# A change to a kernel

A Trainium2 kernel in raw Bass. Each change is traced through the code before it is run; then its result is given, and at the end why.

## The inputs

From the reference program:

~~~python
D_MODEL = 1024
BATCH = 1
SEQ = 256
DEPTH = 1
HG_HEADS = 4
HG_KDIM = 128
HG_VDIM = 128
HG_F = HG_HEADS * HG_KDIM
HG_V = HG_HEADS * HG_VDIM
HG_CHUNK = 64
MLA_HEADS = 8
MLA_NOPE = 64
MLA_ROPE = 32
MLA_VDIM = 64
MLA_QK = MLA_NOPE + MLA_ROPE
MLA_Q_RANK = 256
MLA_KV_RANK = 128
ATTN_BLOCK = 128
ROPE_THETA = 10000.0
N_GROUPS = 8
EXPERTS_PER_GROUP = 8
N_EXPERTS = N_GROUPS * EXPERTS_PER_GROUP
TOP_K = 2
D_EXPERT = 256
MOE_BLOCK = 128
PLE_DIM = 256
EPS = 1e-6
IN_WIDTHS = (HG_F, HG_F, HG_F, HG_V, HG_V, MLA_Q_RANK, MLA_KV_RANK, MLA_ROPE, D_MODEL, D_MODEL)
D_IN = HG_F * 3 + HG_V * 2 + MLA_Q_RANK + MLA_KV_RANK + MLA_ROPE + 2 * D_MODEL
GRID_W = 64
CTX_LEN = 256
CONV_W = 1024
CONV_K = 3
N_HEADS = 16
HEAD_DIM = 64
ATTN_W = N_HEADS * HEAD_DIM
WIN_ROWS_MAX = 8
WIN_COLS = 16
ROPE_BASE = 10000.0
N_BRANCH = 2
IN_SIZES = [CONV_W] * 4 + [ATTN_W] * 4 + [D_MODEL] * N_BRANCH
IN_COLS = sum(IN_SIZES)
K_OFF = 4 * CONV_W + ATTN_W
V_END = 4 * CONV_W + 3 * ATTN_W
def setup_inputs(seed=0):
    out = dict(first_inputs(seed))
    for name, value in second_inputs(seed + 1).items():
        if name != "x":
            out[name + "_2"] = value
    return out
def setup_inputs(seed=0):
    import zlib
    import numpy as np
    out = dict(_drawn_inputs(seed))
    spreads = {}
    factors = {'mla_qa_norm': 3.095,
     'mla_kva_norm': 3.132,
     'q_norm': 4.651,
     'k_norm': 4.314,
     'b_rg': 13.382,
     'b_re': 24.449,
     'conv_b_2': 8.0,
     'rpb_2': 31.596,
     'hg_lb': 3.985,
     'ln_ple': 4.85,
     'b_mod_2': 3.412,
     'post_g_2': 3.894}
    for name, (base, spread) in spreads.items():
        noise = np.random.default_rng([zlib.crc32(name.encode()), seed]).standard_normal(out[name].shape)
        drawn = base * np.exp(spread * noise) if base else spread * noise
        out[name] = __import__('jax').numpy.asarray(drawn.astype(out[name].dtype))
    for name, factor in factors.items():
        out[name] = (out[name] * factor).astype(out[name].dtype)
    return out
~~~

## The kernel

This version passes the check below. Parts that the changes do not touch are left out, as marked.

~~~python
from contextlib import ExitStack
import numpy as np
import concourse.bass as bass
from concourse import mybir
F32 = mybir.dt.float32
I32 = mybir.dt.int32
U8 = mybir.dt.uint8
ALU = mybir.AluOpType
ACT = mybir.ActivationFunctionType
AX_X = mybir.AxisListType.X
P = 128
T = 256
TT = T // P
D = 1024
DK = D // P
EPS = 1e-6
GH, GK = 4, 128
F_FLOOR = float(np.exp(-20.0))
MH, NOPE, ROPE, VD = 8, 64, 32, 64
QK = NOPE + ROPE
QR, KVR = 256, 128
NG, EPG = 8, 8
FE = 256
SLOT = 64
ROUNDS = (T - NG) // SLOT + NG
COL_Q, COL_FF, COL_FB, COL_V, COL_OG = 0, 512, 1024, 1536, 2048
COL_CQ, COL_CKV, COL_GA, COL_GB = 2560, 2816, 2976, 4000
H2, HD = 16, 64
# ... lines 29 to 31 left out
LEVELS = [128, 64, 32, 16, 8, "base_fwd", "base_bwd", "diag"]
# ... lines 33 to 35 left out
for _name, _n in (("pre_g_2", 8), ("b_mod_2", 16), ("conv_w_2", 24), ("conv_b_2", 8), ("c_2", 8), ("c_ctx_2", 8),
                  ("ln_mix", 8), ("ln_ple", 8), ("mla_qa_norm", 2), ("mla_kva_norm", 1), ("hg_lb", 16)):
    VEC_ROWS[_name] = (_at, _n)
# ... lines 39 to 45 stand in the diff
NCONST = _at
def constants():
    c = np.zeros((P, NCONST), np.float32)
    def put(name, value):
        a, n = CONST_COLS[name]
        c[:, a:a + n] = value
    i = np.arange(P)
# ... lines 53 to 65 stand in the diff
    d = np.arange(P) % HD
# ... lines 67 to 73 stand in the diff
    inside = (kc[None, :] >= start[:, None]) & (kc[None, :] < start[:, None] + WIN)
    put("winmask", np.where(inside, 0.0, -1e30))
    put("invfreq", 10000.0 ** (-np.arange(16, dtype=np.float32) / np.float32(16)))
    put("iota_slot", np.arange(P) % SLOT)
# ... lines 78 to 90 left out
def build(nc, a, out):
    with ExitStack() as ctx:
        sems = {}
        def S(name):
            if name not in sems:
                sems[name] = ctx.enter_context(nc.semaphore(name))
            return sems[name]
        def sb(name, shape, dt=F32):
            return ctx.enter_context(nc.sbuf_tensor(name, shape, dt))
        ring = sb("ring", [P, RING, 2048])
        X = sb("X", [P, TT, D])
        HN = sb("HN", [P, TT, D])
        HT = sb("HT", [P, DK, T])
# ... lines 104 to 112 left out
        PG = sb("PG", [P, D])
        POSI = sb("POSI", [P, TT], I32)
        SM = sb("SM", [P, 1200])
        RT = sb("RT", [P, 16], I32)
# ... lines 117 to 138 left out
        def const(name):
            at, n = CONST_COLS[name]
            return CST[:, at:at + n]
        def vec(name, k=0, n=1):
            at = VEC_ROWS[name][0] + k
            return VEC[:, at:at + n]
        def over(ap, *shape):
            return ap.to_broadcast([P] + list(shape))
        ident = const("ident")
# ... lines 148 to 152 left out
        GATE = area(7168, 16, T)
# ... lines 154 to 161 left out
        QKM = area(M0 + 3648, 2, TT, MH * QK)
# ... lines 163 to 173 left out
        OTG = area(M0 + 2048, GH, T)
        OTM = area(M0 + 3072, GH, T)
# ... lines 176 to 179 left out
        PTR = area(5632, 2, T)
# ... lines 181 to 195 left out
        PLT = area(10240, DK, T)
        E0 = 3072
        GA = area(E0 + 12304, DK, T)
# ... lines 199 to 207 left out
        RAW = area(E0 + 16400, 2, 512)
# ... lines 209 to 215 left out
        YF = area(E0 + 10256, TT, D)
        MODT = small(16, 2)
        CC = small(DK, 32)
        CSG = small(DK, 2)
        ACOL = small(2, DK)
# ... lines 221 to 231 left out
        MX, NMX, SUM, RSM = small(2, 2), small(2, 2), small(2, 2), small(2, 2)
        NMX2, SUM2, RSM2 = small(4), small(4), small(4)
        GMX, GEXP, GSM, PGR = small(2), small(TT, 8), small(2), small(2)
        VAL, VMX, GOH = small(TT, 8), small(2), small(TT, 8)
        EL, EL2, M1, M2, O1, O2 = small(TT, 8), small(TT, 8), small(2), small(2), small(TT, 8), small(TT, 8)
        DLT, E2W, DEN, W1, W2 = small(2), small(2), small(2), small(2), small(2)
        WT = small(TT, 8)
# ... lines 239 to 243 left out
        B = [ctx.enter_context(nc.psum_tensor(f"bank{i}", [P, 512], F32)) for i in range(8)]
        def wcols(w, c0, n, k=DK):
# ... lines 246 to 249 left out
        def fill(src, name, feature=True, ncols=256):
# ... lines 251 to 279 left out
        NRA = len(results)
# ... lines 281 to 299 left out
        of = {}
# ... lines 301 to 307 left out
        emptied, _n = {}, {"dve": 0, "act": 0}
        for i, r in enumerate(results):
            e = EMPTIER[r[0]]
            _n[e] += 1
            emptied[i] = (e, _n[e])
        def ready_sem(i):
            return ("res_a", i + 1) if i < NRA else ("res_c", i - NRA + 1)
        def wait_result(eng, i):
# ... lines 316 to 321 stand in the diff
            return max((j for j in range(i) if bank_no[j] == bank_no[i]), default=None)
        PAIRS = EPG // 2
# ... lines 324 to 360 left out
        def slot_view(f):
            _, k, n = fills[f]
            return ring[:, slot_of(f), 0:k * n].rearrange("p (k n) -> p k n", k=k)
        EARLY, SMALL = 16 * 12, 16 * 11
        NORMS = ["x", "lat", "ctx", "qk", "o", "hm", "ple", "two", "y"]
        NORMED = [n for n in NORMS if n not in ("ple", "y")]
        TURNS = ["x", "ctx", "hm", "ple", "two"]
        def nth(tag, seq=NORMS):
            return seq.index(tag) + 1
        block = ctx.enter_context(nc.Block())
        @block.sync
        def _(sp):
# ... lines 373 to 381 left out
            def expert_dma(j, g, extra=False):
                kind, e, half = moe_order[j]
                dst = expert_slot(j, extra)
                arrived = S("arr_extra") if extra else S(f"arr_m{moe_slot(j)}")
                if kind == "down":
                    src = a["w2"][0, bass.ds(g * EPG + e, 1), :, :].rearrange("o (c p) n -> p (o c) n", p=P)
                    sp.dma_start(dst.rearrange("p (c n) -> p c n", c=2), src).then_inc(arrived, 16)
                else:
                    name = ("w1", "w3")[half]
                    src = a[name][0, bass.ds(g * EPG + e, 1), :, :].rearrange("o (p k) n -> p (o k) n", p=P)
# ... lines 392 to 416 left out
            rounds = sp.value_load(RT[0:1, 0:1], min_val=4, max_val=ROUNDS)
# ... lines 418 to 423 left out
            for f in range(NA, NA + NC_):
# ... lines 425 to 428 left out
                sp.dma_start(slot_view(f), fills[f][0]).then_inc(S(f"arr_a{slot_of(f)}"), 16)
            for t in range(TT):
                for half in range(2):
                    sp.wait_ge(S("final"), 2 * t + half + 1)
                    c = slice(512 * half, 512 * half + 512)
                    sp.dma_start(out[0, t * P:t * P + P, c], HN[:, t, c]).then_inc(S("stored"), 16)
# ... lines 435 to 438 left out
        def _(pe):
            def wait_bank(i):
# ... lines 441 to 469 stand in the diff
                        mm.then_inc(S("turned"), 1)
            def cols(tile):
                return lambda k, t: tile[:, t, k * P:k * P + P]
            pe.wait_ge(S("early_in"), EARLY)
            pe.wait_ge(S("early_in"), EARLY)
            pe.transpose(B[0][:, 0:NVEC], VROW[0:NVEC, :], ident[0:NVEC, 0:NVEC]).then_inc(S("vec_ps"), 1)
            pe.wait_ge(S("normed"), nth("x", NORMED))
# ... lines 477 to 524 left out
            def gate_product(n=1):
                for _ in range(n):
                    i, part = gate_halves.pop(0)
# ... lines 528 to 580 left out
            for n, lv in enumerate(LEVELS):
# ... lines 582 to 586 left out
                if n >= 3:
                    pe.wait_ge(S("gla_a"), n - 2)
                for st in range(TT):
                    bank = B[GLA_BANKS[n % 3] + st]
                    for h in range(GH):
                        tt = 1 - st if lv == 128 else st
                        q = QT if lv == "diag" else DEC[n % 2][0].rearrange("p (h t) -> p h t", h=GH)
# ... lines 594 to 600 stand in the diff
                if j >= 2:
                    pe.wait_ge(S("cT"), 2 * j - 2)
                for k in (2 * j, 2 * j + 1):
# ... lines 604 to 611 stand in the diff
                        mm = pe.matmul(B[tt][:, h * P:h * P + P], sc, V[:, st, h * P:h * P + P],
                                       start=(st == 0), stop=(st == TT - 1))
            mm.then_inc(S("gla_o_ps"), 1)
            for c in range(GH):
                for t in range(TT):
                    mm = pe.transpose(B[4 + c // 2][:, (c % 2) * T + t * P:(c % 2) * T + t * P + P],
                                      OM[:, t, c * P:c * P + P], ident)
# ... lines 619 to 627 stand in the diff
                    mm = pe.transpose(B[4 + c // 2][:, (c % 2) * T + t * P:(c % 2) * T + t * P + P],
# ... lines 629 to 643 stand in the diff
            for t in range(TT):
# ... lines 645 to 655 left out
            U, ONE = const("ustrict"), const("ones")[:, 0:P]
            pe.matmul(B[5][:, 0:8], U, GOH[:, 0, :], start=True, stop=True)
            pe.matmul(B[5][:, 8:16], ONE, GOH[:, 0, :], start=True, stop=False)
            pe.matmul(B[5][:, 8:16], U, GOH[:, 1, :], start=False, stop=True)
# ... lines 660 to 666 stand in the diff
                if r is FIRST:
# ... lines 668 to 671 left out
                else:
# ... lines 673 to 679 stand in the diff
                        mm = pe.matmul(B[0][:, k * SLOT:k * SLOT + SLOT], HN[:, t, k * P:k * P + P], SEL[:, t, 0:SLOT],
                                       start=(t == 0), stop=(t == TT - 1))
                mm.then_inc(S("gath_ps"), 1)
            def moe_round(r, first=False):
                def at(n, k):
                    return r * n + k
                def up(p):
                    bank = B[3 + p % 2]
                    if p >= 2:
                        pe.wait_ge(S("hid"), at(PAIRS, p - 1))
# ... lines 690 to 723 left out
                def down(p):
                    pe.wait_ge(S("hht"), at(PAIRS, p + 1))
                    for e in range(2):
# ... lines 727 to 729 left out
                        for c in range(2):
                            for half in range(2):
                                mm = pe.matmul(B[5][half * SLOT:half * SLOT + SLOT, :],
                                               HHT[:, p % 2, c, e * SLOT:e * SLOT + SLOT], w[:, c, half * 512:half * 512 + 512],
                                               start=(p == 0 and e == 0 and c == 0),
                                               stop=(p == PAIRS - 1 and e == 1 and c == 1))
                        mm.then_inc(S("moe_used"), 1)
# ... lines 737 to 746 stand in the diff
                for p in range(PAIRS):
                    if p + 2 == PAIRS:
                        pe.wait_ge(S("sel"), at(1, 2))
# ... lines 750 to 756 left out
                pe.wait_ge(S("yy"), at(1, 1))
                pe.wait_ge(S("gath"), at(1, 2))
                for t in range(TT):
                    for half in range(2):
                        rows = slice(half * SLOT, half * SLOT + SLOT)
# ... lines 762 to 772 stand in the diff
            pe.wait_ge(S("ctx_done"), len(CTX))
            pe.wait_ge(S("table"), 1)
# ... lines 775 to 807 stand in the diff
            def scores2(u):
# ... lines 809 to 829 left out
            for u in range(H2):
                if u + 1 < H2:
                    scores2(u + 1)
                if u % 2 == 0:
                    i, part = conv_out[u // 2]
# ... lines 835 to 837 left out
                for n in (2 * u, 2 * u + 1):
# ... lines 839 to 841 left out
                    for kt in range(4):
# ... lines 843 to 857 stand in the diff
        @block.scalar
        def _(act):
            def sumsq(src, tag):
# ... lines 861 to 863 left out
            def turned(tag, done, gain, dst=HT):
                for k in range(4, 8):
                    if k % 2 == 0:
                        act.wait_ge(S("turned"), 4 * nth(tag, TURNS) - 3 + k // 2)
                    nc.scalar.activation(dst[:, k, :], B[4 + k // 2][:, (k % 2) * T:(k % 2) * T + T], ACT.Copy,
                                         scale=gain(k)).then_inc(S(done), 1)
            for name, (row, n) in VEC_ROWS.items():
                v = a[name]
                if name == "b_mod_2":
                    src = v[0, 0:2048].rearrange("(r p) -> r p", p=P)
                elif name == "conv_w_2":
                    src = v[0].rearrange("k (r p) -> (k r) p", p=P)
                elif name == "hg_lb":
                    src = v.rearrange("d j (r p) -> (d j r) p", p=P)
                elif name == "c_ctx_2":
                    src = v.rearrange("(r p) -> r p", p=P)
                else:
                    src = v[0].rearrange("(r p) -> r p", p=P)
# ... lines 882 to 958 left out
            scale = QK ** -0.5
            def context_turned(j):
                act.wait_ge(S("turned"), 4 * nth("ctx", TURNS) - 3 + j)
                for k in (2 * j, 2 * j + 1):
                    nc.scalar.activation(HT[:, k, :], B[6 + j % 2][:, (k % 2) * T:(k % 2) * T + T], ACT.Identity,
                                         scale=ACOL[:, 1, k:k + 1], bias=MODT[:, k, 1:2]).then_inc(S("cT"), 1)
# ... lines 965 to 969 left out
            def mla_exp(h):
# ... lines 971 to 973 left out
                for t in range(TT):
                    nc.scalar.activation(PR[:, h % 2, t, :], B[4 + h % 2][:, t * T:t * T + T], ACT.Exp, scale=scale,
                                         bias=NMX[:, h % 2, t:t + 1], accum_out=SUM[:, h % 2, t:t + 1])\
# ... lines 977 to 1002 left out
            for n in range(2, len(LEVELS) - 1):
                gla_exp(n)
                if n in (3, 4, 6):
                    gate_copy({3: 5, 4: 6, 6: 7}[n], ACT.Copy)
            act.wait_ge(S("emptied_act"), emptied[of["gate"][-1]][1])
# ... lines 1008 to 1015 stand in the diff
            act.wait_ge(S("acol"), 1)
            context_turned(0)
# ... lines 1018 to 1025 stand in the diff
            act.dma_start(PRAW[:], a["p"][0, 0].rearrange("(t p) d -> p t d", p=P)).then_inc(S("p_in"), 16)
            act.wait_ge(S("emptied_dve"), emptied[of["out"][-1]][1])
            sumsq(X, "hm")
# ... lines 1029 to 1031 left out
            nc.scalar.activation(PTR.rearrange("p a t -> p (a t)"), B[6][:, :], ACT.Copy).then_inc(S("pT"), 1)
            def embedding(n):
                i = of["pp"][n]
                wait_result(act, i)
                nc.scalar.activation(PP[:, :, 256 * n:256 * n + 256], bank_of(i)[:, :].rearrange("p (t c) -> p t c", t=TT),
                                     ACT.Copy).then_inc(S("emptied_act"), 1)
# ... lines 1038 to 1046 left out
            def moe_round(r):
                def at(n, k):
                    return r * n + k
# ... lines 1050 to 1063 left out
                act.wait_ge(S("moe_used"), at(NM, NM))
                nc.scalar.activation(YY, B[5][:, :], ACT.Copy).then_inc(S("yy"), 1)
                if isinstance(r, int) and (r, 3) in CTX_AT:
                    context(CTX_AT[(r, 3)], B[6])
            def context(n, bank):
                act.wait_ge(S("ctx_ps"), n + 1)
                _, kind, c = CTX[n]
                (context_keys if kind == "kc" else context_values)(c, bank).then_inc(S("ctx_done"), 1)
            for r in range(3):
                moe_round(r)
            act.wait_ge(S("table"), 1)
# ... lines 1075 to 1081 stand in the diff
                act.wait_ge(S("ple_x"), n + 1)
                for t in range(TT):
                    ins = nc.scalar.activation(HN[:, t, 256 * n:256 * n + 256], X[:, t, 256 * n:256 * n + 256], ACT.Square,
                                               accum_out=SS2[:, t, n:n + 1])
                return ins
            act.wait_ge(S("sumsq"), nth("ple"))
            for n, i in enumerate(of["ple"]):
# ... lines 1089 to 1091 left out
                if n == 0:
                    act.wait_ge(S("rms"), nth("ple"))
                for t in range(TT):
                    ins = nc.scalar.activation(SG[:, n % 2, t, :], bank_of(i)[:, t * 256:t * 256 + 256], ACT.Sigmoid,
                                               scale=rs["ple"][:, t:t + 1])
                ins.then_inc(S("emptied_act"), 1)
                if n >= 1:
                    square_two(n - 1)
            square_two(3).then_inc(S("sumsq"), 1)
# ... lines 1101 to 1106 stand in the diff
                                     ACT.Sigmoid).then_inc(S("sig2"), 1)
            for name, dst in (("ga", GA), ("gb", GB)):
                for n, i in enumerate(of[name]):
                    wait_result(act, i)
                    nc.scalar.activation(dst[:, 2 * n:2 * n + 2, :].rearrange("p a t -> p (a t)"), bank_of(i)[:, :],
                                         ACT.Sigmoid).then_inc(S("emptied_act"), 1)
# ... lines 1113 to 1135 left out
            def turned_weights(n):
# ... lines 1137 to 1141 left out
                nc.scalar.activation(turned2(c, e)[:, :, t * P:t * P + P],
                                     B[6 + n % 2][:, :].rearrange("p (k q) -> p k q", k=4), ACT.Copy).then_inc(S("na_pt"), 1)
            exp2(0)
            exp2(1)
            for n in range(H2 * TT):
                if n + 2 < H2 * TT:
                    exp2(n + 2)
# ... lines 1149 to 1155 stand in the diff
        M_TMP_Q = area(M0 + 6720, 4, TT, MH * 16)
        def norm_rope(ve, link, s, tmp):
            x = QKM[:, s].rearrange("p t (h d) -> p (t h) d", h=MH)
            link(ve.tensor_tensor(x, x, over(RSH[:, 16 * s:16 * s + 16].unsqueeze(2), 16, QK), ALU.mult))
# ... lines 1160 to 1172 left out
        def _(pool):
# ... lines 1174 to 1181 left out
            for t in range(TT):
                dst = QKM[:, 1, t].rearrange("p (h d) -> p h d", h=MH)
# ... lines 1184 to 1202 left out
            for n, lv in enumerate(LEVELS[:-1]):
# ... lines 1204 to 1208 left out
                if isinstance(lv, int):
# ... lines 1210 to 1217 left out
                    ks = halves(dk)
# ... lines 1219 to 1263 left out
        def _(dve):
            V_ = nc.vector
            links = [0]
            def link(ins):
                links[0] += 1
                ins.then_inc(S("dve_chain"), 1)
                dve.wait_ge(S("dve_chain"), links[0])
# ... lines 1271 to 1282 left out
            def turned(tag, done, gain, ks=range(4), bias=None, first_bank=4, dst=HT):
                for k in ks:
                    if k % 2 == 0:
                        dve.wait_ge(S("turned"), 4 * nth(tag, TURNS) - 3 + k // 2)
                    src = B[first_bank + k // 2][:, (k % 2) * T:(k % 2) * T + T]
                    if bias is None:
                        V_.tensor_scalar(dst[:, k, :], src, gain(k), None, ALU.mult).then_inc(S(done), 1)
                    else:
                        V_.tensor_scalar(HT[:, k, :], src, gain(k), bias(k), ALU.mult, ALU.add).then_inc(S(done), 1)
# ... lines 1292 to 1308 left out
            V_.tensor_copy(CQ[:, :, :], tiles(i)).then_inc(S("emptied_dve"), 1)
            i = of["ckv"][0]
            wait_result(dve, i)
            V_.tensor_copy(CK[:, :, :], tiles(i)[:, :, 0:160]).then_inc(S("emptied_dve"), 1)
# ... lines 1313 to 1334 left out
                V_.tensor_copy(QKM[:, 0, :, 256 * n:256 * n + 256], tiles(i)).then_inc(S("emptied_dve"), 1)
# ... lines 1336 to 1354 left out
            V_.tensor_scalar(KQ, KQ, -1.0, float(np.pi / 2), ALU.mult, ALU.add).then_inc(S("ang"), 1)
# ... lines 1356 to 1398 left out
            scale = QK ** -0.5
# ... lines 1400 to 1409 left out
                V_.tensor_tensor_scan(FC[:, h, :], const("ones"), SF[:, h, :], 0.0, ALU.mult, ALU.add).then_inc(S("fsum"), 1)
                dve.wait_ge(S("fsum"), h + 1)
                V_.memset(BX[:, h, 0:1], 0.0)
                return V_.tensor_tensor_scan(BX[:, h, 1:T], const("ones")[:, 0:T - 1], SF[:, GH + h, 0:T - 1], 0.0,
                                             ALU.mult, ALU.add)
            def gla_operands(n):
                lv = LEVELS[n]
# ... lines 1417 to 1434 left out
            def gla_scores(n):
                lv = LEVELS[n]
                dve.wait_ge(S("gla_s"), n + 1)
# ... lines 1438 to 1443 stand in the diff
                    elif lv == 64:
# ... lines 1445 to 1451 stand in the diff
            for h in range(MH):
                if h + 1 < MH:
# ... lines 1454 to 1461 left out
                V_.tensor_tensor(OM[:, :, h * VD:h * VD + VD], B[h % 2][:, 0:TT * VD].rearrange("p (t v) -> p t v", t=TT),
                                 over(RSM[:, h % 2, :].unsqueeze(2), TT, VD), ALU.mult).then_inc(S("mla_o"), 1)
# ... lines 1464 to 1489 left out
                V_.tensor_tensor(pair(8, n), pair(8, n), bank_of(i)[:, :], ALU.mult).then_inc(S("emptied_dve"), 1)
# ... lines 1491 to 1493 left out
                V_.tensor_tensor(pair(0, n), pair(0, n), bank_of(i)[:, :], ALU.mult).then_inc(S("emptied_dve"), 1)
                dve.wait_ge(S("emptied_dve"), emptied[i][1])
                V_.tensor_tensor(pair(0, n), pair(0, n), pair(8, n), ALU.add).then_inc(S("merged"), 1)
            for n, i in enumerate(of["out"]):
                wait_result(dve, i)
                xs = X[:, :, 256 * n:256 * n + 256]
                V_.tensor_tensor(xs, xs, tiles(i), ALU.add).then_inc(S("emptied_dve"), 1)
# ... lines 1501 to 1519 left out
            V_.tensor_tensor(GEXP, g, over(GMX.unsqueeze(2), TT, 8), ALU.subtract).then_inc(S("gdiff"), 1)
            dve.wait_ge(S("group"), 1)
            for t in range(TT):
                link(V_.tensor_tensor(GEX, LGT[:, t, 8:72].rearrange("p (g e) -> p g e", g=NG),
                                      over(GOH[:, t, :].unsqueeze(2), NG, EPG), ALU.mult))
                link(V_.tensor_reduce(EL[:, t, :], GEX.rearrange("p g e -> p e g"), AX_X, ALU.add))
            link(first_max(EL, M1, O1))
# ... lines 1527 to 1543 stand in the diff
            link(V_.tensor_scalar(NR, CNT, 0.5, None, ALU.is_gt))
            for lot in range(1, T // SLOT):
                link(V_.scalar_tensor_tensor(out=NR, in0=CNT, scalar=SLOT * lot + 0.5, in1=NR, op0=ALU.is_gt, op1=ALU.add))
            link(V_.tensor_scalar(NR[:, 0:1], NR[:, 0:1], 1.0, None, ALU.max))
            link(V_.tensor_tensor_scan(ENDS, const("ones")[:, 0:8], NR, 0.0, ALU.mult, ALU.add))
# ... lines 1549 to 1568 left out
            def moe_round(r):
                def at(n, k):
                    return r * n + k
# ... lines 1572 to 1579 left out
                for p in range(PAIRS):
                    bank = B[3 + p % 2]
                    dve.wait_ge(S("moe_sig"), at(PAIRS, p + 1))
                    V_.tensor_tensor(SGM[:, p % 2], SGM[:, p % 2], bank[:, 0:FE], ALU.mult).then_inc(S("moe_silu"), 1)
                    if p == PAIRS - 1:
                        dve.wait_ge(S("gath_ps"), at(1, 2))
                        gathered()
                    dve.wait_ge(S("moe_silu"), at(PAIRS, p + 1))
                    V_.scalar_tensor_tensor(out=HHR[:, p % 2], in0=bank[:, FE:2 * FE], scalar=WPR[:, p:p + 1],
                                            in1=SGM[:, p % 2], op0=ALU.mult, op1=ALU.mult).then_inc(S("hid"), 1)
                    if p == 0:
                        dve.wait_ge(S("str"), at(1, 1))
# ... lines 1592 to 1604 stand in the diff
                moe_round(r)
            rounds = dve.value_load(RT[0:1, 0:1], min_val=4, max_val=ROUNDS)
            with dve.Fori(3, rounds) as r:
# ... lines 1608 to 1610 left out
            for n, i in enumerate(of["ple"]):
                dve.wait_ge(S("emptied_act"), emptied[i][1])
                link(V_.tensor_tensor(SG[:, n % 2], SG[:, n % 2], PP[:, :, 256 * n:256 * n + 256], ALU.mult))
                xs = X[:, :, 256 * n:256 * n + 256]
                V_.tensor_tensor(xs, xs, SG[:, n % 2], ALU.add).then_inc(S("ple_x"), 1)
# ... lines 1616 to 1622 stand in the diff
            V_.memset(UC[:, :, T + 1:T + 2], 0.0)
            def two(tile, n):
# ... lines 1625 to 1627 left out
            for n, i in enumerate(of["b"]):
                wait_result(dve, i)
                dve.wait_ge(S("emptied_dve"), emptied[of["za"][n]][1])
                V_.tensor_tensor(two(YA, n), two(YA, n), bank_of(i)[:, :], ALU.mult).then_inc(S("emptied_dve"), 1)
            for n, i in enumerate(of["xin"]):
                wait_result(dve, i)
                dve.wait_ge(S("emptied_act"), emptied[of["c"][n]][1])
# ... lines 1635 to 1637 left out
            dve.wait_ge(S("emptied_dve"), emptied[of["xin"][-1]][1])
# ... lines 1639 to 1646 left out
            for m in range(8):
                conv_chunk(m).then_inc(S("conv"), 1)
# ... lines 1649 to 1658 stand in the diff
                if m >= 4:
                    V_.tensor_tensor(dst, dst, RTM[:, m % 2, :], ALU.add).then_inc(S("roped"), 1)
                else:
                    link(V_.tensor_tensor(dst, dst, RTM[:, m % 2, :], ALU.add))
                    V_.tensor_scalar(dst, dst, s, None, ALU.mult).then_inc(S("roped"), 1)
            def conv_gate(n):
                i = of["yconv"][n]
                wait_result(dve, i)
                V_.tensor_tensor(two(GA, n), two(GA, n), bank_of(i)[:, :], ALU.mult).then_inc(S("emptied_dve"), 1)
# ... lines 1668 to 1681 left out
                V_.tensor_tensor(HT[:, c, :], B[0][:, 0:T], ZB[:, c, :], ALU.mult).then_inc(S("na_o"), 1)
# ... lines 1683 to 1698 left out
            for n, i in enumerate(of["yattn"]):
                wait_result(dve, i)
                V_.tensor_tensor(two(GB, n), two(GB, n), bank_of(i)[:, :], ALU.mult).then_inc(S("emptied_dve"), 1)
# ... lines 1702 to 1708 stand in the diff
                dve.wait_ge(S("y_sq"), 4 * t + 4)
                link(V_.tensor_reduce(ss["y"][:, t:t + 1], SSY[:, t, :], AX_X, ALU.add))
                V_.tensor_scalar(ss["y"][:, t:t + 1], ss["y"][:, t:t + 1], 1.0 / D, EPS, ALU.mult, ALU.add)\
                  .then_inc(S("y_ms"), 1)
            def out_final(t, half):
                dve.wait_ge(S("y_gain"), 4 * t + 2 * half + 2)
                dve.wait_ge(S("y_rms"), t + 1)
# ... lines 1716 to 1732 stand in the diff
          "w_in_2", "conv_w_2", "conv_b_2", "w_out_conv_2", "w_out_attn_2", "w_o_2"]
# ... lines 1734 to 1754 left out
~~~

## The check

Each version is built for the chip and then run in the instruction-level simulator with its race detector on. The run must end, and the outputs must be finite and agree with the reference within bounds. A version can fail by a data race, a semaphore race, a deadlock, NaN or inf, wrong values, a read of memory that it has not written, or a refusal by the build. The simulator fills memory that was never written with NaN and refuses most reads of bytes that still belong to an earlier tile.

## Change 1, to the kernel above

~~~diff
--- before.py
+++ after.py
@@ -39,7 +39,7 @@
     _at += _n
 NVEC = _at
 CONST_COLS, _at = {}, 0
-for _name, _n in (("ident", 128), ("ustrict", 128), ("ones", 256), ("rot", 128), ("cosT", 256), ("sinT", 256),
+for _name, _n in (("ident", 128), ("ustrict", 128), ("ones", 256), ("cosT", 256), ("sinT", 256),
                   ("winmask", 256), ("invfreq", 16), ("iota_slot", 128), ("rev8", 8), ("pick2", 2), ("row0", 128), ("round_id", ROUNDS)):
     CONST_COLS[_name] = (_at, _n)
     _at += _n
@@ -53,13 +53,6 @@
     put("ident", np.eye(P))
     put("ustrict", i[:, None] < i[None, :])
     put("ones", 1.0)
-    rot = np.zeros((P, P))
-    for r in range(P):
-        if (r % 32) < 16:
-            rot[r + 16, r] = -1.0
-        else:
-            rot[r - 16, r] = 1.0
-    put("rot", rot)
     half = HD // 2
     inv = 10000.0 ** (-np.arange(0, half, 2, dtype=np.float32) / np.float32(half))
     t = np.arange(T)
@@ -67,7 +60,7 @@
     where = np.where(d[:, None] < 32, (t // GW)[None, :], (t % GW)[None, :]).astype(np.float32)
     ang = where * inv.astype(np.float32)[d % 16][:, None]
     put("cosT", np.cos(ang.astype(np.float64)))
-    put("sinT", np.sin(ang.astype(np.float64)))
+    put("sinT", np.sin(ang.astype(np.float64)) * np.where(i % 32 < 16, -1.0, 1.0)[:, None])
     qc = i % GW
     start = np.clip(qc - WIN // 2, 0, GW - WIN)
     kc = np.arange(T) % GW
@@ -316,6 +309,10 @@
             n, v = ready_sem(i)
             eng.wait_ge(S(n), v)
         bank_no = [2 + n % 2 if r[0] == "gate" else 1 if r[0] == "yconv" else n % 4 for n, r in enumerate(results)]
+        for i, n in zip(of["pp"], (0, 1, 3, 2)):
+            bank_no[i] = n
+        for i, n in zip(of["yattn"], (2, 3, 1, 0)):
+            bank_no[i] = n
         def bank_of(i):
             return B[bank_no[i]]
         def bank_before(i):
@@ -441,29 +438,40 @@
                 if bank_before(i) is not None:
                     e, n = emptied[bank_before(i)]
                     pe.wait_ge(S("emptied_" + e), n)
-            def product(i, act, first=None, parts=(0, 1)):
+            def wait_emptied(i):
+                pe.wait_ge(S("emptied_" + emptied[i][0]), emptied[i][1])
+            def product(i, act, first=None, parts=(0, 1), ks=None, ahead=None):
                 name, f, c0, feature, n = results[i]
-                if first is None and 0 in parts:
+                begins = 0 in parts and (ks is None or 0 in ks)
+                if first is None and begins:
                     wait_bank(i)
-                if c0 == 0 and 0 in parts:
+                if c0 == 0 and begins:
                     wait_slot(pe, f)
                 w, bank = slot_view(f), bank_of(i)
                 k_n = fills[f][1]
                 for part in parts:
-                    for k in range(k_n):
+                    for k in ks or range(k_n):
+                        if ahead is not None and part == parts[0]:
+                            ahead(k)
                         if feature:
                             mm = pe.matmul(bank[:, part * T:part * T + T], w[:, k, c0 + part * P:c0 + part * P + P],
                                            act[:, k, :], start=(k == 0), stop=(k == k_n - 1))
                         else:
                             mm = pe.matmul(bank[:, part * 256:part * 256 + n], act[:, k, part * P:part * P + P],
                                            w[:, k, c0:c0 + n], start=(k == 0), stop=(k == k_n - 1))
-                if 1 in parts:
+                if 1 in parts and (ks is None or k_n - 1 in ks):
                     mm.then_inc(S(ready_sem(i)[0]), 1)
-            def products(name, act):
+            def products(name, act, ahead=None):
                 for i in of[name]:
-                    product(i, act)
-            def turn_rows(src, first_bank=4):
+                    product(i, act, ahead=ahead if i == of[name][0] else None)
+            def pairs_of(sem, base=0):
+                return lambda k: pe.wait_ge(S(sem), base + k // 2 + 1) if k % 2 == 0 else None
+            def two_engines(first, second):
+                return lambda k: pe.wait_ge(S(first if k < 4 else second), k % 4 + 1)
+            def turn_rows(src, first_bank=4, halfway=None):
                 for k in range(DK):
+                    if halfway is not None and k == DK // 2:
+                        halfway()
                     for t in range(TT):
                         mm = pe.transpose(B[first_bank + k // 2][:, (k % 2) * T + t * P:(k % 2) * T + t * P + P], src(k, t), ident)
                     if k % 2 == 1:
@@ -594,7 +602,8 @@
                         k = DEC[n % 2][1].rearrange("p (h t) -> p h t", h=GH)
                         mm = pe.matmul(bank[:, h * P:h * P + P], k[:, h, st * P:st * P + P],
                                        q[:, h, tt * P:tt * P + P], start=True, stop=True)
-                mm.then_inc(S("gla_s"), 1)
+                    if st == TT - 1 or lv == "diag":
+                        mm.then_inc(S("gla_s"), 1)
             def turn_context(j, bank):
                 if j == 0:
                     pe.wait_ge(S("normed"), nth("ctx", NORMED))
@@ -604,8 +613,8 @@
                     for t in range(TT):
                         mm = pe.transpose(bank[:, (k % 2) * T + t * P:(k % 2) * T + t * P + P], HN[:, t, k * P:k * P + P], ident)
                 mm.then_inc(S("turned"), 1)
-            pe.wait_ge(S("gla_a"), len(LEVELS))
             for tt in range(TT):
+                pe.wait_ge(S("gla_a"), len(LEVELS) + tt)
                 for h in range(GH):
                     for st in range(TT):
                         sc = AD[:, st, h, :] if st == tt else AXX[:, st, h, :]
@@ -619,9 +628,8 @@
             mm.then_inc(S("omT_ps"), 1)
             turn_context(0, B[6])
             turn_context(1, B[7])
-            pe.wait_ge(S("omT"), 1)
             pe.wait_ge(S("gla_o"), 1)
-            products("yb", OTM)
+            products("yb", OTM, ahead=pairs_of("omT"))
             pe.wait_ge(S("normed"), nth("o", NORMED))
             for c in range(GH):
                 for t in range(TT):
@@ -629,15 +637,14 @@
                                       OO[:, t, c, :], ident)
             mm.then_inc(S("ogT_ps"), 1)
             turn_context(2, B[6])
-            pe.wait_ge(S("ogT"), 1)
-            products("ya", OTG)
+            products("ya", OTG, ahead=pairs_of("ogT"))
             turn_context(3, B[7])
-            pe.wait_ge(S("merged"), 4)
-            products("out", GATE[:, 0:8, :])
+            products("out", GATE[:, 0:8, :], ahead=pairs_of("merged"))
+            pe.wait_ge(S("cT"), 8)
+            product(of["kc"][0], HT, parts=(0,), ks=range(2))
             pe.wait_ge(S("emptied_dve"), emptied[of["out"][-1]][1])
-            pe.wait_ge(S("cT"), 8)
             turn_rows(lambda k, t: X[:, t, :].rearrange("p (q k) -> p k q", k=DK)[:, k, :])
-            product(of["kc"][0], HT, parts=(0,))
+            product(of["kc"][0], HT, parts=(0,), ks=range(2, DK))
             pe.wait_ge(S("rT_dve"), 4)
             pe.wait_ge(S("rT_act"), 4)
             pe.wait_ge(S("small_in"), SMALL)
@@ -660,7 +667,8 @@
             pe.matmul(B[5][:, 16:24], ONE, GOH[:, 0, :], start=True, stop=False)
             pe.matmul(B[5][:, 16:24], ONE, GOH[:, 1, :], start=False, stop=True).then_inc(S("rank_ps"), 1)
             pe.wait_ge(S("pT"), 1)
-            products("pp", PTR)
+            for i in of["pp"][:-1]:
+                product(i, PTR)
             FIRST = 0
             def slot_in(j, r):
                 n = moe_slot(j)
@@ -673,7 +681,7 @@
                     pe.wait_ge(S(f"arr_m{n}"), r * slot_sum[n] + (slot_after[j] - missing.get(n, 0)))
             def expert_weights(j, r, k):
                 return expert_slot(j, r is FIRST and j in EXTRA).rearrange("p (k n) -> p k n", k=k)
-            SCATTER = (0, 1, 2, 5)
+            SCATTER = (0, 1, 5, 2)
             def gather():
                 for k in range(DK):
                     for t in range(TT):
@@ -737,10 +745,14 @@
                 pe.wait_ge(S("gath"), at(1, 1))
                 up(0)
                 if not first:
-                    pe.wait_ge(S("moe_x"), r)
+                    pe.wait_ge(S("moe_x"), 2 * r + 1)
+                if first:
+                    wait_emptied(of["pp"][3])
                 for t in range(TT):
                     mm = pe.transpose(B[2][:, t * P:t * P + P], SEL[:, t, :], ident)
                 mm.then_inc(S("str_ps"), 1)
+                if first:
+                    pe.wait_ge(S("moe_x"), 1)
                 for t in range(TT):
                     mm = pe.matmul(B[1][:, 0:EPG], SEL[:, t, :], WT[:, t, :], start=(t == 0), stop=(t == TT - 1))
                 mm.then_inc(S("sel_ps"), 1)
@@ -762,11 +774,12 @@
                         mm = pe.matmul(B[SCATTER[2 * t + half]][:, :], STR[rows, t * P:t * P + P], YY[rows, :],
                                        start=True, stop=True)
                 mm.then_inc(S("scat_ps"), 1)
-            for i in range(NRA - 4, NRA):
-                pe.wait_ge(S("emptied_" + emptied[i][0]), emptied[i][1])
             pe.wait_ge(S("normed"), nth("hm", NORMED))
             pe.wait_ge(S("sel"), 1)
+            wait_emptied(of["pp"][0])
             gather()
+            product(of["pp"][-1], PTR)
+            wait_emptied(of["pp"][2])
             moe_round(FIRST, first=True)
             for r in (1, 2):
                 moe_round(r)
@@ -775,33 +788,19 @@
             rounds = pe.value_load(RT[0:1, 0:1], min_val=4, max_val=ROUNDS)
             with pe.Fori(3, rounds) as r:
                 moe_round(r)
-            pe.wait_ge(S("moe_x"), rounds + 0)
-            turn_rows(cols(X))
-            pe.wait_ge(S("pleT_dve"), 4)
-            pe.wait_ge(S("pleT_act"), 4)
+            pe.wait_ge(S("moe_x"), rounds * 2)
+            turn_rows(cols(X), halfway=lambda: pe.wait_ge(S("moe_x"), rounds * 2 + 1))
             for i in of["ple"]:
-                product(i, PLT, first=True)
+                product(i, PLT, first=True, ahead=two_engines("pleT_dve", "pleT_act") if i == of["ple"][0] else None)
             products("vc", HT)
             pe.wait_ge(S("normed"), nth("two", NORMED))
             turn_rows(cols(HN))
-            pe.wait_ge(S("twoT"), 8)
-            for name in ("zb", "ga", "gb", "za", "b", "c", "xin"):
+            products("zb", HT, ahead=two_engines("twoT", "twoT_act"))
+            for name in ("ga", "gb", "za", "b", "c", "xin"):
                 products(name, HT)
-            def rotate(m):
-                i = (of["q2"] + of["k2"])[m]
-                pe.wait_ge(S("emptied_act"), emptied[i][1])
-                if m >= 2:
-                    pe.wait_ge(S("roped"), m - 1)
-                pe.matmul(B[4 + m % 2][:, :], const("rot"), RAW[:, m % 2, :], start=True, stop=True)\
-                  .then_inc(S("rot_ps"), 1)
-            for m, i in enumerate(of["q2"] + of["k2"]):
-                product(i, HT)
-                if m:
-                    rotate(m - 1)
-            product(of["v2"][0], HT)
-            rotate(7)
-            for i in of["v2"][1:]:
-                product(i, HT)
+            products("q2", HT)
+            products("k2", HT)
+            products("v2", HT)
             pe.wait_ge(S("roped"), 8)
             for i in of["v2"]:
                 pe.wait_ge(S("emptied_" + emptied[i][0]), emptied[i][1])
@@ -843,15 +842,15 @@
                         mm = pe.transpose(B[6 + n % 2][:, kt * P:kt * P + P], PR2[:, n % 4, kt * P:kt * P + P], ident)
                     mm.then_inc(S("na_pT"), 1)
             values2(H2 // 2 - 1)
-            pe.wait_ge(S("na_o"), H2 // 2)
-            products("yattn", HT)
-            pe.wait_ge(S("merged2"), 4)
+            products("yattn", HT, ahead=lambda k: pe.wait_ge(S("na_o"), k + 1))
             for t in range(TT):
                 for n, i in enumerate(of["wo"]):
                     _, f, _, _, _ = results[i]
                     if t == 0:
                         wait_slot(pe, f)
                     for k in range(DK):
+                        if t == n == 0:
+                            pairs_of("merged2")(k)
                         mm = pe.matmul(B[4 * t + n][:, 0:256], GA[:, k, t * P:t * P + P], slot_view(f)[:, k, :],
                                        start=(k == 0), stop=(k == DK - 1))
                     mm.then_inc(S("wo_ps"), 1)
@@ -1008,8 +1007,8 @@
             nc.scalar.activation(GATE[:, 2:8, :], GATE[:, 2:8, :], ACT.Sigmoid).then_inc(S("gate_sig"), 1)
             act.wait_ge(S("omT_ps"), 1)
             for c in range(2):
-                ins = nc.scalar.activation(OTM[:, 2 * c:2 * c + 2, :].rearrange("p a t -> p (a t)"), B[4 + c][:, :], ACT.Copy)
-            ins.then_inc(S("omT"), 1)
+                nc.scalar.activation(OTM[:, 2 * c:2 * c + 2, :].rearrange("p a t -> p (a t)"), B[4 + c][:, :], ACT.Copy)\
+                  .then_inc(S("omT"), 1)
             act.wait_ge(S("gla_o"), 1)
             nc.scalar.activation(OSQ, OO.rearrange("p t h v -> p (t h) v"), ACT.Square).then_inc(S("sumsq"), 1)
             act.wait_ge(S("mod_in"), 1)
@@ -1018,8 +1017,8 @@
             context_turned(1)
             act.wait_ge(S("ogT_ps"), 1)
             for c in range(2):
-                ins = nc.scalar.activation(OTG[:, 2 * c:2 * c + 2, :].rearrange("p a t -> p (a t)"), B[4 + c][:, :], ACT.Copy)
-            ins.then_inc(S("ogT"), 1)
+                nc.scalar.activation(OTG[:, 2 * c:2 * c + 2, :].rearrange("p a t -> p (a t)"), B[4 + c][:, :], ACT.Copy)\
+                  .then_inc(S("ogT"), 1)
             context_turned(2)
             context_turned(3)
             act.wait_ge(S("normed"), nth("o", NORMED))
@@ -1075,7 +1074,7 @@
             rounds = act.value_load(RT[0:1, 0:1], min_val=4, max_val=ROUNDS)
             with act.Fori(3, rounds) as r:
                 moe_round(r)
-            act.wait_ge(S("moe_x"), rounds + 0)
+            act.wait_ge(S("moe_x"), rounds * 2 + 1)
             sumsq(X, "ple")
             turned("ple", "pleT_act", lambda k: vec("ln_ple", k), PLT)
             def square_two(n):
@@ -1101,6 +1100,11 @@
             for n, i in enumerate(of["vc"]):
                 wait_result(act, i)
                 context_values(2 + n, bank_of(i)).then_inc(S("emptied_act"), 1)
+            for k in range(4, 8):
+                if k % 2 == 0:
+                    act.wait_ge(S("turned"), 4 * nth("two", TURNS) - 3 + k // 2)
+                nc.scalar.activation(HT[:, k, :], B[4 + k // 2][:, (k % 2) * T:(k % 2) * T + T], ACT.Identity,
+                                     scale=ACOL[:, 0, k:k + 1], bias=MODT[:, k, 0:1]).then_inc(S("twoT_act"), 1)
             for n, i in enumerate(of["zb"]):
                 wait_result(act, i)
                 nc.scalar.activation(ZB[:, 2 * n:2 * n + 2, :].rearrange("p a t -> p (a t)"), bank_of(i)[:, :],
@@ -1149,7 +1153,7 @@
                 turned_weights(n)
             for t in range(TT):
                 for n in range(4):
-                    act.wait_ge(S("y_gain"), 4 * t + n + 1)
+                    act.wait_ge(S("wo_ps"), 4 * t + n + 1)
                     nc.scalar.activation(HN[:, t, 256 * n:256 * n + 256], B[4 * t + n][:, 0:256], ACT.Square,
                                          accum_out=SSY[:, t, n:n + 1]).then_inc(S("y_sq"), 1)
         M_TMP_K = area(M0, 4, TT, MH * 16)
@@ -1438,6 +1442,8 @@
                 if n:
                     dve.wait_ge(S("gla_a"), n)
                 for st in range(TT):
+                    if lv == "diag" and st:
+                        dve.wait_ge(S("gla_s"), n + 2)
                     bank = B[GLA_BANKS[n % 3] + st][:, :].rearrange("p (h t) -> p h t", h=GH)
                     if lv == 128:
                         ins = V_.tensor_copy(AXX[:, st], bank)
@@ -1445,7 +1451,8 @@
                         ins = V_.tensor_copy(AD[:, st], bank)
                     else:
                         ins = V_.copy_predicated(AD[:, st], over(MSK[:, MASK_OF[lv]:MASK_OF[lv] + 1, :], GH, P), bank)
-                ins.then_inc(S("gla_a"), 1)
+                    if st == TT - 1 or lv == "diag":
+                        ins.then_inc(S("gla_a"), 1)
             dve.wait_ge(S("logf"), 1)
             dve.wait_ge(S("qk_pool"), 1)
             mla_max(0)
@@ -1527,17 +1534,6 @@
             link(V_.scalar_tensor_tensor(out=EL2, in0=O1, scalar=-1e30, in1=EL, op0=ALU.mult, op1=ALU.add))
             link(first_max(EL2, M2, O2))
             V_.tensor_tensor(DLT, M2, M1, ALU.subtract).then_inc(S("ediff"), 1)
-            dve.wait_ge(S("gexp"), 1)
-            link(V_.tensor_reduce(GSM, GEXP, AX_X, ALU.add))
-            link(V_.reciprocal(PGR, GSM))
-            dve.wait_ge(S("eexp"), 1)
-            link(V_.tensor_scalar(DEN, E2W, 1.0, None, ALU.add))
-            link(V_.reciprocal(W1, DEN))
-            link(V_.tensor_tensor(W1, W1, PGR, ALU.mult))
-            link(V_.tensor_tensor(W2, W1, E2W, ALU.mult))
-            link(V_.tensor_tensor(O1, O1, over(W1.unsqueeze(2), TT, 8), ALU.mult))
-            link(V_.tensor_tensor(O2, O2, over(W2.unsqueeze(2), TT, 8), ALU.mult))
-            V_.tensor_tensor(WT, O1, O2, ALU.add)
             dve.wait_ge(S("rank_ps"), 1)
             V_.tensor_copy(RK, B[5][:, 0:16].rearrange("p (t g) -> p t g", t=TT))
             link(V_.tensor_copy(CNT, B[5][:, 16:24]))
@@ -1592,13 +1588,24 @@
                         dve.wait_ge(S("pos_next"), at(1, 1))
                         select()
                 dve.wait_ge(S("scat_ps"), at(1, 1))
-                for t in range(TT):
-                    for half in range(2):
+                for half in range(2):
+                    for t in range(TT):
                         xs = X[:, t, half * 512:half * 512 + 512]
-                        ins = V_.tensor_tensor(xs, xs, B[(0, 1, 2, 5)[2 * t + half]][:, :], ALU.add)
-                ins.then_inc(S("moe_x"), 1)
-                dve.wait_ge(S("moe_x"), at(1, 1))
+                        ins = V_.tensor_tensor(xs, xs, B[(0, 1, 5, 2)[2 * t + half]][:, :], ALU.add)
+                    ins.then_inc(S("moe_x"), 1)
+                dve.wait_ge(S("moe_x"), at(2, 3))
             select()
+            dve.wait_ge(S("gexp"), 1)
+            link(V_.tensor_reduce(GSM, GEXP, AX_X, ALU.add))
+            link(V_.reciprocal(PGR, GSM))
+            dve.wait_ge(S("eexp"), 1)
+            link(V_.tensor_scalar(DEN, E2W, 1.0, None, ALU.add))
+            link(V_.reciprocal(W1, DEN))
+            link(V_.tensor_tensor(W1, W1, PGR, ALU.mult))
+            link(V_.tensor_tensor(W2, W1, E2W, ALU.mult))
+            link(V_.tensor_tensor(O1, O1, over(W1.unsqueeze(2), TT, 8), ALU.mult))
+            link(V_.tensor_tensor(O2, O2, over(W2.unsqueeze(2), TT, 8), ALU.mult))
+            V_.tensor_tensor(WT, O1, O2, ALU.add).then_inc(S("moe_x"), 1)
             dve.wait_ge(S("gath_ps"), 1)
             gathered()
             for r in range(3):
@@ -1616,7 +1623,7 @@
             dve.wait_ge(S("sumsq"), nth("two"))
             link(V_.tensor_reduce(ss["two"], SS2, AX_X, ALU.add))
             normalize(X, "two")
-            turned("two", "twoT", lambda k: ACOL[:, 0, k:k + 1], range(DK), lambda k: MODT[:, k, 0:1])
+            turned("two", "twoT", lambda k: ACOL[:, 0, k:k + 1], bias=lambda k: MODT[:, k, 0:1])
             for n, i in enumerate(of["zb"]):
                 silu_result(ZB[:, 2 * n:2 * n + 2, :].rearrange("p a t -> p (a t)"), i, "sig2", n + 1)
             V_.memset(UC[:, :, 0:1], 0.0)
@@ -1649,10 +1656,10 @@
                 s = 1.0 if m >= 4 else HD ** -0.5
                 dst = two(QT2 if m < 4 else KT2, m % 4)
                 i = (of["q2"] + of["k2"])[m]
-                dve.wait_ge(S("rot_ps"), m + 1)
+                dve.wait_ge(S("emptied_act"), emptied[i][1])
                 d3 = dst.rearrange("p (a t) -> p a t", a=2)
-                V_.tensor_tensor(d3, B[4 + m % 2][:, :].rearrange("p (a t) -> p a t", a=2),
-                                 over(const("sinT").unsqueeze(1), 2, T), ALU.mult)
+                link(V_.stream_shuffle(dst, RAW[:, m % 2, :], [(lane + 16) % 32 for lane in range(32)]))
+                V_.tensor_tensor(d3, d3, over(const("sinT").unsqueeze(1), 2, T), ALU.mult)
                 raw = RAW[:, m % 2, :].rearrange("p (a t) -> p a t", a=2)
                 link(V_.tensor_tensor(RTM[:, m % 2, :].rearrange("p (a t) -> p a t", a=2), raw,
                                       over(const("cosT").unsqueeze(1), 2, T), ALU.mult))
@@ -1702,7 +1709,7 @@
                 dve.wait_ge(S("emptied_dve"), emptied[i][1])
                 V_.tensor_tensor(two(GA, n), two(GA, n), two(GB, n), ALU.add).then_inc(S("merged2"), 1)
             def out_gain(t, n):
-                dve.wait_ge(S("wo_ps"), 4 * t + n + 1)
+                dve.wait_ge(S("y_sq"), 4 * t + n + 1)
                 V_.tensor_tensor(YF[:, t, 256 * n:256 * n + 256], B[4 * t + n][:, 0:256], PG[:, 256 * n:256 * n + 256],
                                  ALU.mult).then_inc(S("y_gain"), 1)
             def out_norm(t):
@@ -1716,17 +1723,13 @@
                 c = slice(512 * half, 512 * half + 512)
                 V_.scalar_tensor_tensor(out=HN[:, t, c], in0=YF[:, t, c], scalar=rs["y"][:, t:t + 1], in1=X[:, t, c],
                                         op0=ALU.mult, op1=ALU.add).then_inc(S("final"), 1)
-            for n in range(4):
-                out_gain(0, n)
-            out_norm(0)
-            out_gain(1, 0)
-            for half in range(2):
-                out_final(0, half)
-            for n in range(1, 4):
-                out_gain(1, n)
-            out_norm(1)
-            for half in range(2):
-                out_final(1, half)
+            for t in range(TT):
+                for n in range(3):
+                    out_gain(t, n)
+                out_norm(t)
+                out_gain(t, 3)
+                for half in range(2):
+                    out_final(t, half)
 _NAMES = ["x", "p", "positions", "ln_mix", "w_in", "hg_lb", "hg_onorm", "w_oA", "mla_qa_norm", "mla_kva_norm", "w_uq",
           "w_ukv", "q_norm", "k_norm", "w_oB", "w_out", "ln_moe", "w_rg", "b_rg", "w_re", "b_re", "w1", "w3", "w2",
           "ln_ple", "w_ple_gate", "w_ple_proj", "c_2", "ctx_2", "c_ctx_2", "w_mod_2", "b_mod_2", "pre_g_2", "post_g_2",
~~~

### Trace

1. Inventory, in diff order.
   - Constants: "rot" goes, `sinT` gains a sign.
   - `bank_no`: pp gets 0,1,3,2 and yattn gets 2,3,1,0.
   - `product` gains `ks` and `ahead`; `turn_rows` gains `halfway`.
   - GLA: diag increments `gla_s` and `gla_a` per `st`.
   - omT, ogT, merged, pleT, twoT, na_o and merged2 are waited in parts.
   - kc[0] is split 2 + 6. pp[3] moves after `gather()`. SCATTER becomes (0,1,5,2).
   - `moe_x` is re-based: WT gives 1, each round gives 2.
   - Rotation moves from PE to `stream_shuffle`.
   - ScalarE writes half of HT for "two".
   - At the end, Square runs before the gain.

2. Rotation. The old output row r was the sum of rot[k,r]*raw[k]. For r%32<16 that is -raw[r+16], otherwise +raw[r-16]. The shuffle index (lane+16)%32 swaps the two halves of each 32 lanes, and its own inverse is itself, so its direction does not matter. The sign in `sinT` is -1 for `i % 32 < 16`. `i` is still `np.arange(P)`. The values agree.

3. Ordering of the rotation. DVE waits `emptied_act` for result i before reading RAW. The shuffle is linked before the in-place sin multiply. The next link follows that multiply before `dst` is read, as an in-order engine with a later completion wait. Source and destination are fp32 SBUF [128,512]; the shuffle stays within each 32-lane group. Banks 4 and 5 simply lose a writer. ScalarE's wait before reusing RAW is left out. PE keeps `roped` 8 before the scores.

4. GLA counts. Levels 0..6 give `gla_s` 7; diag gives 8 and 9. DVE at n=7 waits 8, then 9 for st=1. `gla_a` reaches 7, then 8, 9. PE waits 8 for tt=0, which reads AD[:,0] and AXX[:,1] (level 128, done first), and 9 for tt=1. Could tt=0 overwrite a score bank still being read? It writes B[0]; the unread bank is `GLA_BANKS[1] + 1`, never 0. With base 0, B[1] is written only after 9. Closed.

5. Partial waits. omT: c=0 fills chunks 0,1 and PE waits 1 at k=0, 2 at k=2. ogT is the same. merged: pair n covers 2n and 2n+1, with waits 1..4 at k=0,2,4,6. Only the first result and its first part carry waits, and later matmuls follow on PE. Before the next transposes into B[4], B[5], omT has been waited to 2.

6. kc[0] split. The first call has begins true: wait_bank, wait_slot, k=0,1 with start on k=0. `turn_rows` then writes B[4..7] only; a PSUM flag clear reaches only its own bank, as the Trainium skill's PSUM page states, so the open group in banks 0..3 survives. The second call has `0 in ks` false, start never set, stop at k=7. Neither increments, since parts=(0,). Could wait_bank wait for a pp result? The earlier version already called it at this place before pp, with pp over all four banks, so kc has to precede pp in the results. `cT` 8 still comes first.

7. pp[3] moved. PE now waits normed hm, sel 1 and emptied pp[0] before `gather()` in B[0], then issues pp[3] to bank 2. Could ScalarE sit in `embedding(3)` while DVE waits `gexp`? DVE's `select()` now precedes that wait, so sel is given, PE passes gather and pp[3], and ScalarE goes on. The rank products precede pp[0] in PE order and need group choice from the normalized logits, so rms of hm is unlikely to lie behind `embedding(3)`; ScalarE's lines there are left out. PTR is now read while `gathered()` may run, whose destination is also left out.

8. Banks in the first round. wait_emptied(pp[2]) frees bank 3 for `up(0)` and, same counter, pp[1]'s bank 1 for the sel product. Bank 2 is waited by wait_emptied(pp[3]) before the SEL transposes. Bank 0 was waited before gather.

9. moe_x. WT gives 1. Round 0 ends at 3, round 1 at 5, round r at 2r+3; DVE waits `at(2, 3)` = 2r+3. PE at round r waits 2r+1, the end of round r-1: 3 for r=1, 7 for r=3. In the first round it waits 1 before reading WT. After R rounds the count is 2R+1, which ScalarE awaits. PE waits 2R (first half of the last round), then 2R+1 halfway. The first four k read X columns 0..511, exactly half 0. They write B[4], B[5]; half 0 read B[0] and B[5], half 1 reads B[1], B[2]. No bank is shared. SCATTER and the DVE tuple match. `2 * r` puts the integer on the left of a loop value, where printed code has `r * n`; nothing printed shows it refused.

10. WT chain moved. O1, O2, M1, M2 are ready through links before; WT's inputs are not printed as written between. Whether `select()` uses these temporaries is not printed; its purpose is positions.

11. ple and two. For k<4 `pleT_dve` 1..4, for k≥4 `pleT_act` 1..4. Ple skips wait_bank, but its first matmul follows a DVE copy issued after all X additions, so banks 1 and 2 are read. For "two", turned counts are 17+k//2: ScalarE awaits 19 and 20, the pairs k=4,5 and 6,7 in B[6], B[7]. Does it overwrite HT while vc reads it? Those transposes follow products("vc") on PE, whose matmuls complete in program order. zb waits both engines' halves. The scale and bias operands are those kinds `context_turned` already takes, after `acol`.

12. yattn. The first goes to bank 2 after na_o 1. The score banks were read before the last weights were transposed, which PE awaited before values2(7). k=7 waits na_o 8, the last B[0] read, long before yattn[3] uses bank 0. Bank 1 waits yconv through wait_bank. wo t=0 uses B[4..7]; t=1 uses B[0..3] after merged2 4.

13. Ending. ScalarE squares after wo_ps; DVE gain waits y_sq 4t+n+1, so the two reads of a bank are ordered. out_norm(0) waits 4, which ScalarE gives without any DVE result. out_final waits y_gain 2 and 4, at t=1 6 and 8; four gains per t precede it. HN[t] is rewritten after y_sq 4t+4. No cycle.

14. Weighing. No printed line fails. The riskiest access is PE's early write of B[5] at `rounds * 2`; it closes because half 0 read banks 0 and 5. What stays open is pp[3]'s late read of PTR and the omitted waits on ScalarE. The forecast is a pass.

Verdict before the run: it passes the check (chance of passing: 82 in 100).

### Result

The version failed with a data race.

~~~text
PsumBankConflict: PSUM bank conflict (core 0): DVE READ(bank0) and the earlier PE WRITE(bank0) both use PSUM bank 0, partitions 0-31, and nothing orders them: the earlier instruction is PE instruction #3145 and engine DVE is only synchronized with PE instructions through #3144.
Prior Instruction I-4012 :  PE Matmult wait:S[merged2]>=1 out=[dt.float32@bank0_set:[[512, 128], [1, 256]]] in=[dt.float32@ring_set+4096:[[16384, 128], [1, 256]], dt.float32@AR_set+15376:[[25152, 128], [1, 128]]] start_tensor_calc=True stop_tensor_calc=False tile_size=(128, 128) tile_position=(0, 0) 
Current Instruction I-6107 : DVE TensorTensor wait:S[res_c]>=54 out=[dt.float32@AR_set+6656:[[25152, 128], [1, 512]]] in=[dt.float32@AR_set+6656:[[25152, 128], [1, 512]], dt.float32@bank0_set:[[512, 128], [1, 512]]] op=AluOpType.mult  update:S[emptied_dve]++1
~~~

## Trying a fix

The prior line, I-4012, is PE's first `wo` matmul, t = n = k = 0: start set, `merged2` >= 1, reading GA and writing `B[4 * t + n]`, bank 0. The current line, I-6107, is DVE's multiply for yattn[3], also bank 0 under the new order 2, 3, 1, 0, after `res_c` 54. That result is PE's #3144 and the new write is #3145. `merged2` 1 proves only that yattn[0] was read; the old wait for 4 covered every bank. `pairs_of("merged2")` set the fault off. A repair must give the first `wo` group a bank whose reader precedes `merged2` 1, such as bank 2, yattn[0]'s. Putting yattn[0] in bank 0 would instead meet the last attention read there. Waiting for 4 would undo the partial wait. Writer, Square and gain share the map; the other partial waits keep their banks ordered.

~~~diff
--- before.py
+++ after.py
@@ -316,4 +316,6 @@
         def bank_of(i):
             return B[bank_no[i]]
+        def wo_bank(t, n):
+            return B[(2, 1, 0, 3, 4, 5, 6, 7)[4 * t + n]]
         def bank_before(i):
             return max((j for j in range(i) if bank_no[j] == bank_no[i]), default=None)
@@ -852,5 +854,5 @@
                         if t == n == 0:
                             pairs_of("merged2")(k)
-                        mm = pe.matmul(B[4 * t + n][:, 0:256], GA[:, k, t * P:t * P + P], slot_view(f)[:, k, :],
+                        mm = pe.matmul(wo_bank(t, n)[:, 0:256], GA[:, k, t * P:t * P + P], slot_view(f)[:, k, :],
                                        start=(k == 0), stop=(k == DK - 1))
                     mm.then_inc(S("wo_ps"), 1)
@@ -1155,5 +1157,5 @@
                 for n in range(4):
                     act.wait_ge(S("wo_ps"), 4 * t + n + 1)
-                    nc.scalar.activation(HN[:, t, 256 * n:256 * n + 256], B[4 * t + n][:, 0:256], ACT.Square,
+                    nc.scalar.activation(HN[:, t, 256 * n:256 * n + 256], wo_bank(t, n)[:, 0:256], ACT.Square,
                                          accum_out=SSY[:, t, n:n + 1]).then_inc(S("y_sq"), 1)
         M_TMP_K = area(M0, 4, TT, MH * 16)
@@ -1711,5 +1713,5 @@
             def out_gain(t, n):
                 dve.wait_ge(S("y_sq"), 4 * t + n + 1)
-                V_.tensor_tensor(YF[:, t, 256 * n:256 * n + 256], B[4 * t + n][:, 0:256], PG[:, 256 * n:256 * n + 256],
+                V_.tensor_tensor(YF[:, t, 256 * n:256 * n + 256], wo_bank(t, n)[:, 0:256], PG[:, 256 * n:256 * n + 256],
                                  ALU.mult).then_inc(S("y_gain"), 1)
             def out_norm(t):
~~~

Bank 2's yattn read lies before `merged2` 1, which the first `wo` matmul awaits. Its k = 6 matmul awaits 4, so banks 1, 0 and 3 are free for the next three groups. ScalarE and DVE read through the same map, and no count or size changes. The remaining risk is a second fault in the reordered ending, which the first run may not have reached, or a left-out access to these banks. A pass is likely. Chance of passing: 88 in 100.

The patched version passed the check.

The pass confirms that bank 2 is free for the first `wo` group once `merged2` is 1, and no second fault shows; the patched version was not run on a chip. The patch cures the fault and gives up no part of the change: the partial `merged2` waits stay. `wait_emptied(of["yattn"][-1])` before the first `wo` matmul would also do, but would give up nearly all of that early start. The sentence in the try that a repair must move the first `wo` group to another bank is therefore too strict: with this wait the group could stay in bank 0.

## Why change 1 failed

A partial wait on `merged2` frees only the banks whose readers come before the counted increment. The rule comes from the message: two engines on one bank and quadrant (here bank 0, partitions 0-31) need an order. The removed wait for 4 supplied it.

A chip would be harmed (not run). `start=(k == 0)` can overwrite columns 0 to 255 of a result not yet read. The Trainium skill's PSUM page also says that TensorE and VectorE together on one bank and quadrant raise `PSUM_COLLISION`.

The trace in hindsight. Step 12 went wrong. It states "wo t=0 uses B[4..7]; t=1 uses B[0..3] after merged2 4". The printed line is `B[4 * t + n]`, so t=0 uses banks 0 to 3 and t=1 uses banks 4 to 7. The numbers were written without putting t=0 into the index.

The same step notes that yattn[3] uses bank 0, but it follows only the earlier users of that bank. The next writer is never set against DVE's read of the yattn result, `V_.tensor_tensor(two(GB, n), two(GB, n), bank_of(i)[:, :], ALU.mult)`. With index 0 and the wait value 1 at k=0, the gap was visible in the diff.

Step 5 checked the `merged` waits mainly as guards of the data in GATE, and no step asks what the partial `merged2` waits leave unguarded. Step 14's "No printed line fails" falls with step 12.

To carry over. When one full wait is split into partial waits for an operand, check also which output bank each product issued before the full count writes, and whether the old full wait was what freed it. Work out the bank index with the actual loop values, beginning with the first, and compare it with the banks of all results that may still be unread at that count.
